# A change to a kernel

A Trainium2 kernel in Tile for eight cores. Each change is traced through the code before it is run; then its result is given, and at the end why.

## The inputs

From the reference program:

~~~python
D_MODEL = 1024
BATCH = 1
SEQ = 1024
DEPTH = 2
N_A = DEPTH // 2
N_B = DEPTH - N_A
N_META = 16
A_EXPAND = 128
A_HEADS = D_MODEL // A_EXPAND
A_DV = D_MODEL // A_HEADS
A_CHUNK = 64
B_HEADS = 16
B_HDIM = D_MODEL // B_HEADS
Q_BLOCK = 128
FG_BIAS_INIT = 2.0
D_FF = ((8 * D_MODEL // 3 + 63) // 64) * 64
CONV_W = 3
EPS = 1e-6
kernel_name = "yoco_hgrn2_fox_hybrid"
_drawn_inputs = setup_float32
def setup_float32(seed: int = 0) -> dict:
    key = jax.random.key(0)
    ks = jax.random.split(key, 16)
    D = D_MODEL
    def nrm(k, shape, scale):
        return jax.random.normal(k, shape, jnp.float32) * scale
    return {
        "x": nrm(ks[0], (BATCH, SEQ, D), 1.0),
        "meta_tokens": nrm(ks[1], (N_META, D), 1.0),
        "norm_gains": 1.0 + nrm(ks[2], (DEPTH, 4, D), 0.05),
        "a_w_in": nrm(ks[3], (N_A, D, 4 * D), D ** -0.5),
        "a_lb_logits": nrm(ks[4], (N_A + 1, D), 0.1),
        "a_head_norm": 1.0 + nrm(ks[5], (N_A, D), 0.05),
        "a_w_out": nrm(ks[6], (N_A, D, D), D ** -0.5),
        "kv_norm": 1.0 + nrm(ks[7], (D,), 0.05),
        "kv_w": nrm(ks[8], (D, 2 * D + B_HEADS), D ** -0.5),
        "fg_b": FG_BIAS_INIT + nrm(ks[9], (B_HEADS,), 0.1),
        "b_w_q": nrm(ks[10], (N_B, D, D), D ** -0.5),
        "b_w_out": nrm(ks[11], (N_B, D, D), D ** -0.5),
        "ffn_w_up": nrm(ks[12], (DEPTH, D, 2 * D_FF), D ** -0.5),
        "ffn_conv": nrm(ks[13], (DEPTH, CONV_W, 2 * D_FF), CONV_W ** -0.5),
        "ffn_w_down": nrm(ks[14], (DEPTH, D_FF, D), D_FF ** -0.5),
    }
def setup_float32(seed=0):
    import zlib
    import numpy as np
    out = dict(_drawn_inputs(seed))
    spreads = {}
    factors = {}
    for name, (base, spread) in spreads.items():
        noise = np.random.default_rng([zlib.crc32(name.encode()), seed]).standard_normal(out[name].shape)
        drawn = base * np.exp(spread * noise) if base else spread * noise
        out[name] = __import__('jax').numpy.asarray(drawn.astype(out[name].dtype))
    for name, factor in factors.items():
        out[name] = (out[name] * factor).astype(out[name].dtype)
    return out
def setup_inputs():
    return {k: jnp.asarray(v).astype(jnp.bfloat16) for k, v in setup_float32(0).items()}
~~~

## The kernel

This version passes the check below. Parts that the changes do not touch are left out, as marked.

~~~python
from concourse import mybir
import concourse.bass as bass
AF = mybir.ActivationFunctionType
OP = mybir.AluOpType
BF = mybir.dt.bfloat16
F32 = mybir.dt.float32
GROUPS = [list(range(8))]
EPS = 1e-6
NEG = -1e30
MT = (128, 128, 88)
NTOK = (66, 64)
OFF = (2, 0)
def input_shard_spec():
    c8 = ("core_a", "core_b", "hbm")
    return {
        "meta_tokens": (c8, None),
        "a_lb_logits": (None, c8),
        "a_head_norm": (None, c8),
        "fg_b": (c8,),
        "b_w_q": (None, None, c8),
    }
def kernel(tc, ins, outs):
    nc = tc.nc
    V, S, P, T, SY = nc.vector, nc.scalar, nc.gpsimd, nc.tensor, nc.sync
    out = outs[0]
    pid = nc.sync.partition_id()
    import contextlib
    es = contextlib.ExitStack()
    with es:
        cst = es.enter_context(tc.sbuf_pool(name="cst", bufs=1))
        wts = es.enter_context(tc.sbuf_pool(name="wts", bufs=1))
        act = es.enter_context(tc.sbuf_pool(name="act", bufs=1))
        wk = es.enter_context(tc.sbuf_pool(name="wk", bufs=2))
        pbig = es.enter_context(tc.psum_pool(name="pbig", bufs=2))
        pmix = es.enter_context(tc.psum_pool(name="pmix", bufs=1))
        psm = es.enter_context(tc.psum_pool(name="psm", bufs=2))
        def big():
            return pbig.tile([128, 1024], F32, name="big", tag="big")
        def mixp():
            return pmix.tile([128, 1024], F32, name="mix", tag="mix")
        def sm():
            return psm.tile([128, 512], F32, name="sm", tag="sm")
        def smb():
            return psm.tile([128, 1024], BF, name="smb", tag="sm")
        def wf(n=528, bufs=6):
            return wk.tile([128, n], F32, name="wf", tag="wf%d" % n, bufs=bufs)
        def wb(n=528, bufs=8):
            return wk.tile([128, n], BF, name="wb", tag="wb%d" % n, bufs=bufs)
        xr = []
        for w in range(2):
            t = wk.tile([128, 1024], BF, name="xr%d" % w, tag="scr", bufs=2)
            if w == 0:
                SY.dma_start(out=t[0:2, :], in_=ins["meta_tokens"][:, :])
            SY.dma_start(out=t[OFF[w]:NTOK[w], :], in_=ins["x"][0, bass.ds(pid * 64 + 512 * w, 64), :])
            xr.append(t)
        rows = cst.tile([128, 128], BF, name="rows")
        V.memset(rows[:], 0.0)
        SY.dma_start(out=rows[0:64, :], in_=ins["norm_gains"][:, :, :].rearrange("l i (k c) -> (l i k) c", c=128))
        SY.dma_start(out=rows[64:72, :], in_=ins["kv_norm"][:].rearrange("(k c) -> k c", c=128))
        SY.dma_start(out=rows[72:74, :], in_=ins["a_lb_logits"][:, :])
        SY.dma_start(out=rows[74:75, :], in_=ins["a_head_norm"][:, :])
        for half in range(2):
            for j in range(3):
                r0 = 75 + half * 18 + j * 6
                SY.dma_start(
                    out=rows[r0:r0 + 6, 0:MT[j]],
                    in_=ins["ffn_conv"][:, :, bass.ds(pid * 344 + (2752 * half + 128 * j), MT[j])].rearrange("l c n -> (l c) n"),
                )
        fgb = cst.tile([128, 2], BF, name="fgb")
        SY.dma_start(out=fgb[:], in_=ins["fg_b"][:].partition_broadcast(128))
        def load_cols(dst, src2d, c0, n):
            SY.dma_start(out=dst, in_=src2d[:, bass.ds(c0, n)].rearrange("(k p) n -> p k n", p=128))
        w_in = wts.tile([128, 8, 512], BF, name="w_in", tag="w_qkv")
        for j in (1, 3, 0, 2):
            load_cols(w_in[:, :, j * 128:(j + 1) * 128], ins["a_w_in"][0], pid * 128 + 1024 * j, 128)
        def load_wo(name, src):
            t = wts.tile([128, 8, 1024], BF, name=name, tag="w_o")
            for q in range(4):
                SY.dma_start(out=t[:, 2 * q:2 * q + 2, :], in_=src[256 * q:256 * q + 256, :].rearrange("(k p) n -> p k n", p=128))
            return t
        def load_up(l):
            t = wts.tile([128, 8, 688], BF, name="w_up%d" % l, tag="w_up")
            for half in range(2):
                load_cols(t[:, :, 344 * half:344 * half + 344], ins["ffn_w_up"][l], pid * 344 + 2752 * half, 344)
            return t
        def load_down(l):
            t = wts.tile([128, 8, 3, 1024], BF, name="w_dn%d" % l, tag="w_dn")
            src = ins["ffn_w_down"][l].rearrange("(s q) n -> q s n", q=344)
            for j in range(3):
                for hh in range(4):
                    SY.dma_start(out=t[0:MT[j], 2 * hh:2 * hh + 2, j, :], in_=src[128 * j:128 * j + MT[j], 2 * hh:2 * hh + 2, :])
            return t
        onesB = cst.tile([128, 128], BF, name="onesB")
        V.memset(onesB[:], 1.0)
        onesF = cst.tile([128, 128], F32, name="onesF")
        V.memset(onesF[:], 1.0)
        identF = cst.tile([128, 128], F32, name="identF")
        P.affine_select(out=identF[:], in_=onesF[:], pattern=[[-1, 128]], compare_op=OP.is_equal, fill=0.0, base=0, channel_multiplier=1)
        identB = cst.tile([128, 128], BF, name="identB")
        V.tensor_copy(out=identB[:], in_=identF[:])
        nhalf = cst.tile([128, 1], F32, name="nhalf")
        V.memset(nhalf[:], -0.5)
        epsc = cst.tile([128, 1], F32, name="epsc")
        V.memset(epsc[:], EPS)
        onec = cst.tile([128, 1], F32, name="onec")
        V.memset(onec[:], 1.0)
        maskA = cst.tile([128, 4, 128], BF, name="maskA")
        V.memset(maskA[:], 1.0)
        P.affine_select(out=maskA[:], in_=maskA[:], pattern=[[0, 4], [1, 128]], compare_op=OP.is_ge, fill=0.0, base=0, channel_multiplier=-1)
        V.memset(maskA[0:64, :, 64:128], 0.0)
        mscan = cst.tile([128, 528], F32, name="mscan")
        V.memset(mscan[:], 1.0)
        V.memset(mscan[:, 0:512].rearrange("p (c t) -> p c t", t=64)[:, :, 0:1], 0.0)
        V.memset(mscan[:, 512:513], 0.0)
        triU = cst.tile([128, 128], F32, name="triU")
        P.affine_select(out=triU[:], in_=onesF[:], pattern=[[1, 128]], compare_op=OP.is_ge, fill=0.0, base=0, channel_multiplier=-1)
        IS = cst.tile([128, 2, 128], BF, name="IS")
        mS = cst.tile([128, 2, 128], BF, name="mS")
        mT = cst.tile([128, 2, 128], BF, name="mT")
        V.memset(mS[:], 0.0)
        V.memset(mT[:], 0.0)
        for h in range(2):
            for e in range(2):
                sl = slice(64 * h, 64 * h + 64)
                V.tensor_copy(out=IS[sl, e, :], in_=identF[64 * e:64 * e + 64, :])
                P.affine_select(out=mS[sl, e, :], in_=mS[sl, e, :], pattern=[[-1, 128]], compare_op=OP.is_ge, fill=NEG, base=64 * e, channel_multiplier=1)
                P.affine_select(out=mT[sl, e, :], in_=mT[sl, e, :], pattern=[[1, 128]], compare_op=OP.is_ge, fill=NEG, base=-64 * e, channel_multiplier=-1)
        ps = smb()
        T.transpose(ps[:, 0:128], rows[:], identB[:])
        cols = cst.tile([128, 128], F32, name="cols")
        V.tensor_copy(out=cols[:], in_=ps[:, 0:128])
        def gcol(l, i, k):
            r = (l * 4 + i) * 8 + k
            return cols[:, r:r + 1]
        def convcol(l, tap, half, j):
            r = 75 + half * 18 + j * 6 + l * 3 + tap
            return cols[:MT[j], r:r + 1]
        V.tensor_scalar(out=cols[:, 93:111], in0=cols[:, 93:111], scalar1=0.5, scalar2=None, op0=OP.mult)
        lbt = cst.tile([128, 8], F32, name="lbt")
        V.tensor_tensor(out=lbt[:, 0:1], in0=cols[:, 72:73], in1=cols[:, 73:74], op=OP.subtract)
        S.activation(out=lbt[:, 1:2], in_=lbt[:, 0:1], func=AF.Tanh, scale=0.5)
        V.tensor_scalar(out=lbt[:, 2:3], in0=lbt[:, 1:2], scalar1=-0.25, scalar2=0.25, op0=OP.mult, op1=OP.add)
        V.tensor_scalar(out=lbt[:, 3:4], in0=lbt[:, 2:3], scalar1=-1.0, scalar2=None, op0=OP.mult)
        V.tensor_scalar(out=lbt[:, 4:5], in0=lbt[:, 2:3], scalar1=-1.0, scalar2=1.0, op0=OP.mult, op1=OP.add)
        V.tensor_scalar(out=lbt[:, 5:6], in0=cols[:, 74:75], scalar1=0.5, scalar2=None, op0=OP.mult)
        c1, c1n, c1m, hg = lbt[:, 2:3], lbt[:, 3:4], lbt[:, 4:5], lbt[:, 5:6]
        fgf = cst.tile([128, 2], F32, name="fgf")
        V.tensor_copy(out=fgf[:], in_=fgb[:])
        h = [act.tile([128, 8, NTOK[w]], F32, name="h%d" % w) for w in range(2)]
        xa = [act.tile([128, 8, 8, NTOK[w]], BF, name="xa%d" % w, tag="xa%d" % w) for w in range(2)]
        oS = [act.tile([128, 8, NTOK[w]], BF, name="oS%d" % w) for w in range(2)]
        oR = [act.tile([128, 8, NTOK[w]], BF, name="oR%d" % w) for w in range(2)]
        fS = [act.tile([128, 8, 3, NTOK[w]], BF, name="fS%d" % w) for w in range(2)]
        fR = [act.tile([128, 8, 3, NTOK[w]], BF, name="fR%d" % w) for w in range(2)]
        for w in range(2):
            P.memset(fS[w][:], 0.0)
        S_f = [act.tile([128, 128], F32, name="S_f%d" % i) for i in range(2)]
        V.memset(S_f[0][:], 0.0)
        def gather(dst, src, pat, w):
            with tc.collective(replica_groups=GROUPS, shared_outs=[dst], sems=1, stream="w%d" % w) as cc:
                (recv,) = cc.sems
                inc = cc.remote_dma_broadcast_einops(dst, src, remote_sem=recv, repeat=pat)
                cc.wait_inc(recv, inc, acquire=[dst])
        def alltoall(dst, src, pat, w):
            with tc.collective(replica_groups=GROUPS, shared_outs=[dst], sems=1, stream="w%d" % w) as cc:
                (recv,) = cc.sems
                inc = cc.remote_dma_broadcast_einops(dst, src, remote_sem=recv, rearrange=pat)
                cc.wait_inc(recv, inc, acquire=[dst])
        def rstd_bc(sq, n):
            p1 = sm()
            for k in range(8):
                T.matmul(p1[:n, 0:1], lhsT=sq[:, k, :], rhs=onesB[:, 0:1], start=(k == 0), stop=(k == 7))
            ms = wk.tile([128, 2], F32, name="ms", tag="ms", bufs=4)
            V.tensor_scalar(out=ms[:n, 0:1], in0=p1[:n, 0:1], scalar1=1.0 / 1024, scalar2=EPS, op0=OP.mult, op1=OP.add)
            P.tensor_tensor(out=ms[:n, 1:2], in0=ms[:n, 0:1], in1=nhalf[:n, :], op=OP.pow)
            p2 = sm()
            T.matmul(p2[:, 0:n], lhsT=ms[:n, 1:2].to_broadcast([n, 128]), rhs=identF[:n, 0:n], start=True, stop=True)
            return p2
        def kbc(p2, n):
            return p2[:, 0:n].unsqueeze(1).to_broadcast([128, 8, n])
        def norm_send_(w):
            n = NTOK[w]
            sq = wk.tile([128, 8, 66], BF, name="sqn", tag="sqn")[:, :, 0:n]
            S.activation(out=sq, in_=h[w][:], func=AF.Square)
            p2 = rstd_bc(sq, n)
            xh = wk.tile([128, 528], BF, name="xh", tag="xh")[:, 0:8 * n].rearrange("p (k n) -> p k n", n=n)
            V.tensor_tensor(out=xh, in0=h[w][:], in1=kbc(p2, n), op=OP.mult)
            gather(xa[w][:], xh, "R p k f -> S p R k f", w)
        def post_norm(w, mp, l, i):
            n = NTOK[w]
            sq = wk.tile([128, 8, 66], BF, name="sqn", tag="sqn")[:, :, 0:n]
            mg = wk.tile([128, 8, 66], F32, name="mg", tag="mg", bufs=3)[:, :, 0:n]
            for b in range(2):
                S.activation(out=sq[:, 4 * b:4 * b + 4, :], in_=mp[:, 512 * b:512 * b + 4 * n].rearrange("p (k n) -> p k n", n=n), func=AF.Square)
            for k in range(8):
                c0 = 512 * (k // 4) + (k % 4) * n
                S.activation(out=mg[:, k, :], in_=mp[:, c0:c0 + n], func=AF.Copy, scale=gcol(l, i, k))
            p2 = rstd_bc(sq, n)
            V.tensor_tensor(out=mg, in0=mg, in1=kbc(p2, n), op=OP.mult)
            V.tensor_tensor(out=h[w][:], in0=h[w][:], in1=mg, op=OP.add)
        def real(ap3, w):
            return ap3[:, :, OFF[w]:OFF[w] + 64]
        def stage0_(w):
            n = NTOK[w]
            pt = smb()
            for k in range(8):
                T.transpose(pt[:, k * n:(k + 1) * n], xr[w][:n, k * 128:(k + 1) * 128], identB[:n, :n])
            V.tensor_copy(out=h[w][:], in_=pt[:, 0:8 * n].rearrange("p (k n) -> p k n", n=n))
            norm_send_(w)
        def fold(wt, n0, n1, g0):
            for k in range(8):
                V.tensor_scalar(out=wt[:, k, n0:n1], in0=wt[:, k, n0:n1], scalar1=cols[:, g0 + k:g0 + k + 1], scalar2=None, op0=OP.mult)
        def proj(w, wt, c0, m, pt):
            for k in range(8):
                T.matmul(pt[:m, 0:512], lhsT=wt[:, k, c0:c0 + m], rhs=xa[w][:, :, k, OFF[w]:OFF[w] + 64], start=(k == 0), stop=(k == 7))
                if w == 0:
                    T.matmul(pt[:m, 512:528], lhsT=wt[:, k, c0:c0 + m], rhs=xa[0][:, :, k, 0:2], start=(k == 0), stop=(k == 7))
        def natural(pv, offs, w, wt, a, b, off_m, xm):
            for j in range(4):
                for k in range(8):
                    for e in range(2):
                        T.matmul(pv[64 * e:64 * e + 64, offs[j]:offs[j] + b - a], lhsT=xa[w][:, 2 * j + e, k, OFF[w]:OFF[w] + 64], rhs=wt[:, k, a:b],
                                 start=(k == 0), stop=(k == 7), skip_group_check=True)
            if w == 0:
                for k in range(8):
                    T.matmul(pv[0:16, off_m:off_m + b - a], lhsT=xm[:, k, :], rhs=wt[:, k, a:b], start=(k == 0), stop=(k == 7), skip_group_check=True)
        def meta_cols():
            xm = wk.tile([128, 8, 16], BF, name="xm")
            V.tensor_copy(out=xm[:].rearrange("p k (r t) -> p k r t", t=2), in_=xa[0][:, :, :, 0:2].rearrange("p r k t -> p k r t"))
            return xm
        Sb = {}
        state = {"s": 0}
        def stageA_(w):
            W = 528 if w == 0 else 512
# ... lines 235 to 271 left out
            vn = wk.tile([128, 640], BF, name="vn", bufs=2)
# ... lines 273 to 280 left out
            kn = wk.tile([128, 640], BF, name="kn", bufs=2)
# ... lines 282 to 293 left out
            Sw = wk.tile([128, 9, 128], BF, name="Sw", bufs=2)
            def step(pd, c0, decay, slot):
                s_in, s_out = S_f[state["s"]], S_f[1 - state["s"]]
                V.scalar_tensor_tensor(out=s_out[:], in0=s_in[:], scalar=decay, in1=pd[:, c0:c0 + 128], op0=OP.mult, op1=OP.add)
                state["s"] = 1 - state["s"]
                if slot is not None:
                    P.tensor_copy(out=slot, in_=s_out[:])
# ... lines 301 to 342 left out
        def stageC_(w, wo, l):
            n = NTOK[w]
            mp = mixp()
            for m in range(8):
                c0 = 512 * (m // 4) + (m % 4) * n
                for r in range(8):
                    T.matmul(mp[:, c0:c0 + n], lhsT=wo[:, r, m * 128:(m + 1) * 128], rhs=oR[w][:, r, :], start=(r == 0), stop=(r == 7))
            post_norm(w, mp, l, 1)
            norm_send_(w)
        halo = {}
        def stageD_(w, wu, l):
            W = 528 if w == 0 else 512
            for j in range(3):
                m = MT[j]
                y = []
                for half in range(2):
                    pu = big()
                    proj(w, wu, 344 * half + 128 * j, m, pu)
                    a = [wk.tile([128, 530], BF, name="ct", tag="ct", bufs=7) for _ in range(3)]
                    for tap in (2, 1, 0):
                        sft = 2 - tap
                        cc = convcol(l, tap, half, j)
                        eng_dve = (tap == 0 and half == 0)
                        pieces = [(16 if w == 0 else 0, 0, 512)]
                        if w == 0:
                            pieces.append((0, 512, 16))
                        for (d0, s0, ln_) in pieces:
                            if eng_dve:
                                V.tensor_scalar(out=a[tap][:m, d0 + sft:d0 + sft + ln_], in0=pu[:m, s0:s0 + ln_], scalar1=cc, scalar2=None, op0=OP.mult)
                            else:
                                S.activation(out=a[tap][:m, d0 + sft:d0 + sft + ln_], in_=pu[:m, s0:s0 + ln_], func=AF.Copy, scale=cc)
                        if sft:
                            hk = (l, j, half, tap)
                            if w == 0:
                                V.memset(a[tap][:m, 0:sft], 0.0)
                                ht = act.tile([128, 2], BF, name="halo_%d_%d_%d" % (j, half, tap), tag="halo_%d_%d_%d" % (j, half, tap))
                                V.tensor_copy(out=ht[:m, 0:sft], in_=a[tap][:m, 528:528 + sft])
                                halo[hk] = ht
                            else:
                                V.tensor_copy(out=a[tap][:m, 0:sft], in_=halo[hk][:m, 0:sft])
                    yy = wb()
                    V.tensor_tensor(out=yy[:m, :W], in0=a[2][:m, :W], in1=a[1][:m, :W], op=OP.add)
                    V.tensor_tensor(out=yy[:m, :W], in0=yy[:m, :W], in1=a[0][:m, :W], op=OP.add)
                    y.append(yy)
                th = wb()
                S.activation(out=th[:m, :W], in_=y[0][:m, :W], func=AF.Tanh, scale=0.5)
                pr = wb()
                V.tensor_tensor(out=pr[:m, :W], in0=y[0][:m, :W], in1=y[1][:m, :W], op=OP.mult)
                r0 = 16 if w == 0 else 0
                V.scalar_tensor_tensor(out=fS[w][:m, :, j, OFF[w]:OFF[w] + 64], in0=th[:m, r0:r0 + 512].rearrange("p (r t) -> p r t", t=64), scalar=1.0,
                                       in1=pr[:m, r0:r0 + 512].rearrange("p (r t) -> p r t", t=64), op0=OP.add, op1=OP.mult)
                if w == 0:
                    V.scalar_tensor_tensor(out=fS[w][:m, :, j, 0:2], in0=th[:m, 0:16].rearrange("p (r t) -> p r t", t=2), scalar=1.0,
                                           in1=pr[:m, 0:16].rearrange("p (r t) -> p r t", t=2), op0=OP.add, op1=OP.mult)
            alltoall(fR[w][:], fS[w][:], "R p S j f -> S p R j f", w)
        def stageE_(w, wd, l):
            n = NTOK[w]
            mp = mixp()
            for m in range(8):
                c0 = 512 * (m // 4) + (m % 4) * n
                for r in range(8):
                    for j in range(3):
                        T.matmul(mp[:, c0:c0 + n], lhsT=wd[:MT[j], r, j, m * 128:(m + 1) * 128], rhs=fR[w][:MT[j], r, j, :], start=(r == 0 and j == 0), stop=(r == 7 and j == 2))
            post_norm(w, mp, l, 3)
        qT = [act.tile([128, 528], BF, name="qT%d" % w) for w in range(2)]
        kT = act.tile([128, 1040], BF, name="kT")
        va = act.tile([128, 9, 2, 128], BF, name="va")
        P.memset(va[:], 1.0)
        lsum = act.tile([128, 12, 2], F32, name="lsum")
        V.memset(lsum[:, 0, :], 0.0)
        negc = act.tile([128, 9, 2], F32, name="negc")
        ncb = act.tile([128, 2, 1040], F32, name="ncb")
        m4 = [act.tile([128, 128], BF, name="m4_%d" % i) for i in range(2)]
        for t in m4:
            V.memset(t[:], 0.0)
        shr = [act.tile([128, 528], BF, name="shr%d" % w) for w in range(2)]
        def stageF_(w):
            pq = big()
            proj(w, w_kvq, 0, 128, pq)
            W = 528 if w == 0 else 512
            S.activation(out=qT[w][:, :W], in_=pq[:, :W], func=AF.Copy, scale=0.125)
            pk = big()
            proj(w, w_kvq, 128, 128, pk)
            S.activation(out=kT[:, 16 + 512 * w:528 + 512 * w], in_=pk[:, 0:512], func=AF.Copy)
            if w == 0:
                S.activation(out=kT[:, 0:16], in_=pk[:, 512:528], func=AF.Copy)
            pv = big()
            offs = [0, 130, 512, 642]
# ... lines 431 to 438 left out
            z = wk.tile([128, 5, 2], F32, name="z")
# ... lines 440 to 446 left out
            zn = wk.tile([128, 5, 2], F32, name="zn")
# ... lines 448 to 450 left out
            ez = wk.tile([128, 5, 2], F32, name="ez")
            S.activation(out=ez[:, :nt, :], in_=zn[:, :nt, :], func=AF.Exp)
            lz = wk.tile([128, 5, 2], F32, name="lz")
            S.activation(out=lz[:, :nt, :], in_=ez[:, :nt, :], func=AF.Ln, bias=onec[:])
            ls = wk.tile([128, 5, 2], F32, name="ls")
# ... lines 456 to 465 left out
            for i, j in enumerate(order):
                tg = a0 + i
                T.matmul(pc[:, 2 * tg:2 * tg + 2], lhsT=triU[:], rhs=ls[:, j, :], start=True, stop=False)
                T.matmul(pc[:, 2 * tg:2 * tg + 2], lhsT=onesF[:], rhs=lsum[:, tg, :], start=False, stop=True)
            nn = len(order)
            V.tensor_scalar(out=negc[:, a0:a0 + nn, :], in0=pc[:, 2 * a0:2 * (a0 + nn)].rearrange("p (t h) -> p t h", h=2), scalar1=-1.0, scalar2=None, op0=OP.mult)
            for hh in range(2):
                pb = big()
                if w == 0:
                    T.matmul(pb[:, 512:528], lhsT=negc[0:16, 0, hh:hh + 1].to_broadcast([16, 128]), rhs=identF[0:16, 0:16], start=True, stop=True)
                for j in range(4):
                    T.matmul(pb[:, 128 * j:128 * j + 128], lhsT=negc[:, t0 + j, hh:hh + 1].to_broadcast([128, 128]), rhs=identF[:], start=True, stop=True)
                S.activation(out=ncb[:, hh, 16 + 512 * w:528 + 512 * w], in_=pb[:, 0:512], func=AF.Copy)
                if w == 0:
                    S.activation(out=ncb[:, hh, 0:16], in_=pb[:, 512:528], func=AF.Copy)
        mrow = cst.tile([128, 1], F32, name="mrow")
        V.memset(mrow[:], 0.0)
        V.memset(mrow[0:16, :], 1.0)
        def stageG_(w):
            hs = [slice(0, 64), slice(64, 128)]
            tiles = ([-1] if w == 0 else []) + list(range(4))
            for i in tiles:
# ... lines 488 to 491 left out
                mx = wk.tile([128, 2], F32, name="mx", bufs=4)
                m4t = m4[i % 2]
                ext = [sm(), sm()] if nk > 1024 else None
                pss = [big(), big()]
                nb = [(c, min(c + 512, nk)) for c in range(0, nk, 512)]
                d0 = nk - 128 if i >= 0 else 0
                dn = 128 if i >= 0 else 16
                def dst(hh, a, b):
                    return pss[hh][:nq, a:b] if a < 1024 else ext[hh][:nq, 0:b - a]
                for hh in range(2):
# ... lines 502 to 509 left out
                for hh in range(2):
                    n1 = min(nk, 1024)
                    scr = wk.tile([128, 1024], BF, name="scr", tag="scr", bufs=2)
                    V.tensor_tensor_reduce(out=scr[:nq, 0:n1], in0=pss[hh][:nq, 0:n1], in1=ncb[:nq, hh, 0:n1], scale=1.0, scalar=NEG, op0=OP.add, op1=OP.max, accum_out=mx[:nq, hh:hh + 1])
                    if ext is not None:
                        mx2 = wk.tile([128, 2], F32, name="mx2", bufs=2)
# ... lines 516 to 524 left out
            for kt in kts:
# ... lines 526 to 530 left out
                pt2 = wk.tile([128, 2, 528], BF, name="pt2", tag="mg", bufs=3)
# ... lines 532 to 548 left out
                if pm is not None:
                    pmm = wk.tile([128, 2, 16], BF, name="pmm")
# ... lines 551 to 561 left out
            W = 528 if w == 0 else 512
# ... lines 563 to 570 left out
        def stageZ_(w):
            hb = wk.tile([128, 528], BF, name="hb", tag="xh")[:, 0:512].rearrange("p (k n) -> p k n", n=64)
# ... lines 573 to 577 left out
            ob = wk.tile([128, 528], BF, name="ob", tag="sqn")[:, 0:512]
            V.tensor_copy(out=ob, in_=pt[:, 0:512])
            og = act.tile([128, 8, 512], BF, name="og%d" % w, tag="xa%d" % w)
            gather(og[:], ob, "R p f -> S p R f", w)
            for c in range(2):
                SY.dma_start(out=out[0, 512 * w:512 * w + 512, 512 * c:512 * c + 512].rearrange("(r t) f -> t r f", t=64), in_=og[64 * c:64 * c + 64, :, :])
        def sc(fn):
            def run(w, *a):
                with nc.named_scope("%s%d" % (fn.__name__, w)):
                    return fn(w, *a)
            return run
        stage0, stageA, stageC, stageD, stageE, stageF, stageG, stageZ, norm_send = [sc(f) for f in (stage0_, stageA_, stageC_, stageD_, stageE_, stageF_, stageG_, stageZ_, norm_send_)]
        stage0(0)
        stage0(1)
        fold(w_in, 0, 512, 0)
        wo = load_wo("w_out", ins["a_w_out"][0])
        wu = load_up(0)
        wd = load_down(0)
        stageA(0)
        fold(wu, 0, 688, 16)
        stageC(0, wo, 0)
        stageA(1)
        w_kvq = wts.tile([128, 8, 386], BF, name="w_kvq", tag="w_qkv2")
        SY.dma_start(out=w_kvq[:, :, 0:128], in_=ins["b_w_q"][0].rearrange("(k p) n -> p k n", p=128))
        load_cols(w_kvq[:, :, 128:256], ins["kv_w"], pid * 128, 128)
        load_cols(w_kvq[:, :, 256:384], ins["kv_w"], pid * 128 + 1024, 128)
        load_cols(w_kvq[:, :, 384:386], ins["kv_w"], pid * 2 + 2048, 2)
        stageD(0, wu, 0)
        stageC(1, wo, 0)
        wo = load_wo("b_w_out", ins["b_w_out"][0])
        fold(w_kvq, 0, 128, 32)
        fold(w_kvq, 128, 386, 64)
        stageE(0, wd, 0)
        norm_send(0)
        stageD(1, wu, 0)
        wu = load_up(1)
        fold(wu, 0, 688, 48)
        stageF(0)
        stageE(1, wd, 0)
        norm_send(1)
        wd = load_down(1)
        stageG(0)
        stageF(1)
        stageC(0, wo, 1)
        stageG(1)
        stageD(0, wu, 1)
        stageC(1, wo, 1)
        stageE(0, wd, 1)
        stageZ(0)
        stageD(1, wu, 1)
        stageE(1, wd, 1)
        stageZ(1)
~~~

## The check

Each version is built for the chip and then run in the instruction-level simulator with its race detector on. The run must end, and the outputs must be finite and agree with the reference within bounds. A version can fail by a data race, a semaphore race, a deadlock, NaN or inf, wrong values, a read of memory that it has not written, or a refusal by the build. The simulator fills memory that was never written with NaN and refuses most reads of bytes that still belong to an earlier tile. Tile gives a tile its slot at its first write; tiles of one tag take their slots in the order in which the code first writes them, while other ready work may be reordered; a deadlock over slots is found when the kernel is built.

## Change 1, to the kernel above

~~~diff
--- before.py
+++ after.py
@@ -19,9 +19,18 @@
         "fg_b": (c8,),
         "b_w_q": (None, None, c8),
     }
+class PE:
+    def __init__(self, eng):
+        self.eng, self.last = eng, None
+    def matmul(self, *a, **k):
+        self.last = self.eng.matmul(*a, **k)
+        return self.last
+    def transpose(self, *a, **k):
+        self.last = self.eng.transpose(*a, **k)
+        return self.last
 def kernel(tc, ins, outs):
     nc = tc.nc
-    V, S, P, T, SY = nc.vector, nc.scalar, nc.gpsimd, nc.tensor, nc.sync
+    V, S, P, T, SY = nc.vector, nc.scalar, nc.gpsimd, PE(nc.tensor), nc.sync
     out = outs[0]
     pid = nc.sync.partition_id()
     import contextlib
@@ -50,46 +59,55 @@
         for w in range(2):
             t = wk.tile([128, 1024], BF, name="xr%d" % w, tag="scr", bufs=2)
             if w == 0:
-                SY.dma_start(out=t[0:2, :], in_=ins["meta_tokens"][:, :])
+                S.dma_start(out=t[0:2, :], in_=ins["meta_tokens"][:, :])
             SY.dma_start(out=t[OFF[w]:NTOK[w], :], in_=ins["x"][0, bass.ds(pid * 64 + 512 * w, 64), :])
             xr.append(t)
-        rows = cst.tile([128, 128], BF, name="rows")
-        V.memset(rows[:], 0.0)
-        SY.dma_start(out=rows[0:64, :], in_=ins["norm_gains"][:, :, :].rearrange("l i (k c) -> (l i k) c", c=128))
-        SY.dma_start(out=rows[64:72, :], in_=ins["kv_norm"][:].rearrange("(k c) -> k c", c=128))
-        SY.dma_start(out=rows[72:74, :], in_=ins["a_lb_logits"][:, :])
-        SY.dma_start(out=rows[74:75, :], in_=ins["a_head_norm"][:, :])
-        for half in range(2):
-            for j in range(3):
-                r0 = 75 + half * 18 + j * 6
-                SY.dma_start(
-                    out=rows[r0:r0 + 6, 0:MT[j]],
-                    in_=ins["ffn_conv"][:, :, bass.ds(pid * 344 + (2752 * half + 128 * j), MT[j])].rearrange("l c n -> (l c) n"),
-                )
-        fgb = cst.tile([128, 2], BF, name="fgb")
-        SY.dma_start(out=fgb[:], in_=ins["fg_b"][:].partition_broadcast(128))
+        pend = []
+        def pump(n):
+            for _ in range(min(n, len(pend))):
+                d = pend.pop(0)()
+                if T.last is not None:
+                    tc.add_manual_dep(d.ins, T.last.ins.name, mybir.DependencyInfo(mybir.DependencyClass.Sync, mybir.DependencyReason.DATA), reason="paced weight load")
         def load_cols(dst, src2d, c0, n):
-            SY.dma_start(out=dst, in_=src2d[:, bass.ds(c0, n)].rearrange("(k p) n -> p k n", p=128))
+            return SY.dma_start(out=dst, in_=src2d[:, bass.ds(c0, n)].rearrange("(k p) n -> p k n", p=128))
         w_in = wts.tile([128, 8, 512], BF, name="w_in", tag="w_qkv")
         for j in (1, 3, 0, 2):
             load_cols(w_in[:, :, j * 128:(j + 1) * 128], ins["a_w_in"][0], pid * 128 + 1024 * j, 128)
         def load_wo(name, src):
             t = wts.tile([128, 8, 1024], BF, name=name, tag="w_o")
             for q in range(4):
-                SY.dma_start(out=t[:, 2 * q:2 * q + 2, :], in_=src[256 * q:256 * q + 256, :].rearrange("(k p) n -> p k n", p=128))
+                pend.append(lambda q=q: SY.dma_start(out=t[:, 2 * q:2 * q + 2, :], in_=src[256 * q:256 * q + 256, :].rearrange("(k p) n -> p k n", p=128)))
             return t
         def load_up(l):
             t = wts.tile([128, 8, 688], BF, name="w_up%d" % l, tag="w_up")
             for half in range(2):
-                load_cols(t[:, :, 344 * half:344 * half + 344], ins["ffn_w_up"][l], pid * 344 + 2752 * half, 344)
+                for q in range(2):
+                    pend.append(lambda half=half, q=q: SY.dma_start(out=t[:, 4 * q:4 * q + 4, 344 * half:344 * half + 344],
+                                in_=ins["ffn_w_up"][l, 512 * q:512 * q + 512, bass.ds(pid * 344 + 2752 * half, 344)].rearrange("(k p) n -> p k n", p=128)))
             return t
         def load_down(l):
             t = wts.tile([128, 8, 3, 1024], BF, name="w_dn%d" % l, tag="w_dn")
             src = ins["ffn_w_down"][l].rearrange("(s q) n -> q s n", q=344)
-            for j in range(3):
-                for hh in range(4):
-                    SY.dma_start(out=t[0:MT[j], 2 * hh:2 * hh + 2, j, :], in_=src[128 * j:128 * j + MT[j], 2 * hh:2 * hh + 2, :])
+            for hh in range(4):
+                for j in range(3):
+                    pend.append(lambda j=j, hh=hh: SY.dma_start(out=t[0:MT[j], 2 * hh:2 * hh + 2, j, :], in_=src[128 * j:128 * j + MT[j], 2 * hh:2 * hh + 2, :]))
             return t
+        def load_kvq():
+            t = wts.tile([128, 8, 386], BF, name="w_kvq", tag="w_qkv2")
+            pend.append(lambda: SY.dma_start(out=t[:, :, 0:128], in_=ins["b_w_q"][0].rearrange("(k p) n -> p k n", p=128)))
+            pend.append(lambda: load_cols(t[:, :, 128:256], ins["kv_w"], pid * 128, 128))
+            pend.append(lambda: load_cols(t[:, :, 256:384], ins["kv_w"], pid * 128 + 1024, 128))
+            pend.append(lambda: load_cols(t[:, :, 384:386], ins["kv_w"], pid * 2 + 2048, 2))
+            return t
+        rows = cst.tile([128, 128], BF, name="rows")
+        rows2 = cst.tile([128, 128], BF, name="rows2")
+        V.memset(rows[:], 0.0)
+        V.memset(rows2[:], 0.0)
+        S.dma_start(out=rows[0:64, :], in_=ins["norm_gains"][:, :, :].rearrange("l i (k c) -> (l i k) c", c=128))
+        S.dma_start(out=rows[64:72, :], in_=ins["kv_norm"][:].rearrange("(k c) -> k c", c=128))
+        S.dma_start(out=rows[72:74, :], in_=ins["a_lb_logits"][:, :])
+        S.dma_start(out=rows[74:75, :], in_=ins["a_head_norm"][:, :])
+        fgb = cst.tile([128, 2], BF, name="fgb")
         onesB = cst.tile([128, 128], BF, name="onesB")
         V.memset(onesB[:], 1.0)
         onesF = cst.tile([128, 128], F32, name="onesF")
@@ -105,57 +123,69 @@
         onec = cst.tile([128, 1], F32, name="onec")
         V.memset(onec[:], 1.0)
         maskA = cst.tile([128, 4, 128], BF, name="maskA")
-        V.memset(maskA[:], 1.0)
-        P.affine_select(out=maskA[:], in_=maskA[:], pattern=[[0, 4], [1, 128]], compare_op=OP.is_ge, fill=0.0, base=0, channel_multiplier=-1)
-        V.memset(maskA[0:64, :, 64:128], 0.0)
         mscan = cst.tile([128, 528], F32, name="mscan")
-        V.memset(mscan[:], 1.0)
-        V.memset(mscan[:, 0:512].rearrange("p (c t) -> p c t", t=64)[:, :, 0:1], 0.0)
-        V.memset(mscan[:, 512:513], 0.0)
         triU = cst.tile([128, 128], F32, name="triU")
-        P.affine_select(out=triU[:], in_=onesF[:], pattern=[[1, 128]], compare_op=OP.is_ge, fill=0.0, base=0, channel_multiplier=-1)
         IS = cst.tile([128, 2, 128], BF, name="IS")
         mS = cst.tile([128, 2, 128], BF, name="mS")
         mT = cst.tile([128, 2, 128], BF, name="mT")
-        V.memset(mS[:], 0.0)
-        V.memset(mT[:], 0.0)
-        for h in range(2):
-            for e in range(2):
-                sl = slice(64 * h, 64 * h + 64)
-                V.tensor_copy(out=IS[sl, e, :], in_=identF[64 * e:64 * e + 64, :])
-                P.affine_select(out=mS[sl, e, :], in_=mS[sl, e, :], pattern=[[-1, 128]], compare_op=OP.is_ge, fill=NEG, base=64 * e, channel_multiplier=1)
-                P.affine_select(out=mT[sl, e, :], in_=mT[sl, e, :], pattern=[[1, 128]], compare_op=OP.is_ge, fill=NEG, base=-64 * e, channel_multiplier=-1)
-        ps = smb()
-        T.transpose(ps[:, 0:128], rows[:], identB[:])
         cols = cst.tile([128, 128], F32, name="cols")
-        V.tensor_copy(out=cols[:], in_=ps[:, 0:128])
+        cols2 = cst.tile([128, 128], F32, name="cols2")
+        lbt = cst.tile([128, 8], F32, name="lbt")
+        c1, c1n, c1m, hg = lbt[:, 2:3], lbt[:, 3:4], lbt[:, 4:5], lbt[:, 5:6]
+        fgf = cst.tile([128, 2], F32, name="fgf")
         def gcol(l, i, k):
             r = (l * 4 + i) * 8 + k
             return cols[:, r:r + 1]
         def convcol(l, tap, half, j):
-            r = 75 + half * 18 + j * 6 + l * 3 + tap
-            return cols[:MT[j], r:r + 1]
-        V.tensor_scalar(out=cols[:, 93:111], in0=cols[:, 93:111], scalar1=0.5, scalar2=None, op0=OP.mult)
-        lbt = cst.tile([128, 8], F32, name="lbt")
-        V.tensor_tensor(out=lbt[:, 0:1], in0=cols[:, 72:73], in1=cols[:, 73:74], op=OP.subtract)
-        S.activation(out=lbt[:, 1:2], in_=lbt[:, 0:1], func=AF.Tanh, scale=0.5)
-        V.tensor_scalar(out=lbt[:, 2:3], in0=lbt[:, 1:2], scalar1=-0.25, scalar2=0.25, op0=OP.mult, op1=OP.add)
-        V.tensor_scalar(out=lbt[:, 3:4], in0=lbt[:, 2:3], scalar1=-1.0, scalar2=None, op0=OP.mult)
-        V.tensor_scalar(out=lbt[:, 4:5], in0=lbt[:, 2:3], scalar1=-1.0, scalar2=1.0, op0=OP.mult, op1=OP.add)
-        V.tensor_scalar(out=lbt[:, 5:6], in0=cols[:, 74:75], scalar1=0.5, scalar2=None, op0=OP.mult)
-        c1, c1n, c1m, hg = lbt[:, 2:3], lbt[:, 3:4], lbt[:, 4:5], lbt[:, 5:6]
-        fgf = cst.tile([128, 2], F32, name="fgf")
-        V.tensor_copy(out=fgf[:], in_=fgb[:])
+            r = half * 18 + j * 6 + l * 3 + tap
+            return cols2[:MT[j], r:r + 1]
+        def consts1():
+            ps = smb()
+            T.transpose(ps[:, 0:128], rows[:], identB[:])
+            V.tensor_copy(out=cols[:], in_=ps[:, 0:128])
+            V.tensor_tensor(out=lbt[:, 0:1], in0=cols[:, 72:73], in1=cols[:, 73:74], op=OP.subtract)
+            S.activation(out=lbt[:, 1:2], in_=lbt[:, 0:1], func=AF.Tanh, scale=0.5)
+            V.tensor_scalar(out=lbt[:, 2:3], in0=lbt[:, 1:2], scalar1=-0.25, scalar2=0.25, op0=OP.mult, op1=OP.add)
+            V.tensor_scalar(out=lbt[:, 3:4], in0=lbt[:, 2:3], scalar1=-1.0, scalar2=None, op0=OP.mult)
+            V.tensor_scalar(out=lbt[:, 4:5], in0=lbt[:, 2:3], scalar1=-1.0, scalar2=1.0, op0=OP.mult, op1=OP.add)
+            V.tensor_scalar(out=lbt[:, 5:6], in0=cols[:, 74:75], scalar1=0.5, scalar2=None, op0=OP.mult)
+            V.memset(maskA[:], 1.0)
+            P.affine_select(out=maskA[:], in_=maskA[:], pattern=[[0, 4], [1, 128]], compare_op=OP.is_ge, fill=0.0, base=0, channel_multiplier=-1)
+            V.memset(maskA[0:64, :, 64:128], 0.0)
+            V.memset(mscan[:], 1.0)
+            V.memset(mscan[:, 0:512].rearrange("p (c t) -> p c t", t=64)[:, :, 0:1], 0.0)
+            V.memset(mscan[:, 512:513], 0.0)
+            for w in range(2):
+                V.memset(fS[w][:, :, 2, :], 0.0)
+            V.memset(S_f[0][:], 0.0)
+        def consts2():
+            for half in range(2):
+                for j in range(3):
+                    r0 = half * 18 + j * 6
+                    SY.dma_start(out=rows2[r0:r0 + 6, 0:MT[j]], in_=ins["ffn_conv"][:, :, bass.ds(pid * 344 + (2752 * half + 128 * j), MT[j])].rearrange("l c n -> (l c) n"))
+            SY.dma_start(out=fgb[:], in_=ins["fg_b"][:].partition_broadcast(128))
+        def consts3():
+            ps = smb()
+            T.transpose(ps[:, 0:128], rows2[:], identB[:])
+            V.tensor_copy(out=cols2[:], in_=ps[:, 0:128])
+            V.tensor_scalar(out=cols2[:, 18:36], in0=cols2[:, 18:36], scalar1=0.5, scalar2=None, op0=OP.mult)
+            V.tensor_copy(out=fgf[:], in_=fgb[:])
+            P.affine_select(out=triU[:], in_=onesF[:], pattern=[[1, 128]], compare_op=OP.is_ge, fill=0.0, base=0, channel_multiplier=-1)
+            V.memset(mS[:], 0.0)
+            V.memset(mT[:], 0.0)
+            for h in range(2):
+                for e in range(2):
+                    sl = slice(64 * h, 64 * h + 64)
+                    V.tensor_copy(out=IS[sl, e, :], in_=identF[64 * e:64 * e + 64, :])
+                    P.affine_select(out=mS[sl, e, :], in_=mS[sl, e, :], pattern=[[-1, 128]], compare_op=OP.is_ge, fill=NEG, base=64 * e, channel_multiplier=1)
+                    P.affine_select(out=mT[sl, e, :], in_=mT[sl, e, :], pattern=[[1, 128]], compare_op=OP.is_ge, fill=NEG, base=-64 * e, channel_multiplier=-1)
         h = [act.tile([128, 8, NTOK[w]], F32, name="h%d" % w) for w in range(2)]
         xa = [act.tile([128, 8, 8, NTOK[w]], BF, name="xa%d" % w, tag="xa%d" % w) for w in range(2)]
         oS = [act.tile([128, 8, NTOK[w]], BF, name="oS%d" % w) for w in range(2)]
         oR = [act.tile([128, 8, NTOK[w]], BF, name="oR%d" % w) for w in range(2)]
         fS = [act.tile([128, 8, 3, NTOK[w]], BF, name="fS%d" % w) for w in range(2)]
         fR = [act.tile([128, 8, 3, NTOK[w]], BF, name="fR%d" % w) for w in range(2)]
-        for w in range(2):
-            P.memset(fS[w][:], 0.0)
         S_f = [act.tile([128, 128], F32, name="S_f%d" % i) for i in range(2)]
-        V.memset(S_f[0][:], 0.0)
         def gather(dst, src, pat, w):
             with tc.collective(replica_groups=GROUPS, shared_outs=[dst], sems=1, stream="w%d" % w) as cc:
                 (recv,) = cc.sems
@@ -178,26 +208,33 @@
             return p2
         def kbc(p2, n):
             return p2[:, 0:n].unsqueeze(1).to_broadcast([128, 8, n])
-        def norm_send_(w):
+        def norm_send_(w, g0=None):
             n = NTOK[w]
-            sq = wk.tile([128, 8, 66], BF, name="sqn", tag="sqn")[:, :, 0:n]
-            S.activation(out=sq, in_=h[w][:], func=AF.Square)
-            p2 = rstd_bc(sq, n)
-            xh = wk.tile([128, 528], BF, name="xh", tag="xh")[:, 0:8 * n].rearrange("p (k n) -> p k n", n=n)
-            V.tensor_tensor(out=xh, in0=h[w][:], in1=kbc(p2, n), op=OP.mult)
-            gather(xa[w][:], xh, "R p k f -> S p R k f", w)
+            with tc.high_priority():
+                sq = wk.tile([128, 8, 66], BF, name="sqn", tag="sqn")[:, :, 0:n]
+                S.activation(out=sq, in_=h[w][:], func=AF.Square)
+                src = h[w][:]
+                if g0 is not None:
+                    src = wk.tile([128, 8, 66], F32, name="mg", tag="mg", bufs=3)[:, :, 0:n]
+                    V.tensor_tensor(out=src, in0=h[w][:], in1=cols[:, g0:g0 + 8].unsqueeze(2).to_broadcast([128, 8, n]), op=OP.mult)
+                p2 = rstd_bc(sq, n)
+                xh = wk.tile([128, 528], BF, name="xh", tag="xh")[:, 0:8 * n].rearrange("p (k n) -> p k n", n=n)
+                V.tensor_tensor(out=xh, in0=src, in1=kbc(p2, n), op=OP.mult)
+                gather(xa[w][:], xh, "R p k f -> S p R k f", w)
         def post_norm(w, mp, l, i):
             n = NTOK[w]
-            sq = wk.tile([128, 8, 66], BF, name="sqn", tag="sqn")[:, :, 0:n]
-            mg = wk.tile([128, 8, 66], F32, name="mg", tag="mg", bufs=3)[:, :, 0:n]
-            for b in range(2):
-                S.activation(out=sq[:, 4 * b:4 * b + 4, :], in_=mp[:, 512 * b:512 * b + 4 * n].rearrange("p (k n) -> p k n", n=n), func=AF.Square)
-            for k in range(8):
-                c0 = 512 * (k // 4) + (k % 4) * n
-                S.activation(out=mg[:, k, :], in_=mp[:, c0:c0 + n], func=AF.Copy, scale=gcol(l, i, k))
-            p2 = rstd_bc(sq, n)
-            V.tensor_tensor(out=mg, in0=mg, in1=kbc(p2, n), op=OP.mult)
-            V.tensor_tensor(out=h[w][:], in0=h[w][:], in1=mg, op=OP.add)
+            with tc.high_priority():
+                sq = wk.tile([128, 8, 66], BF, name="sqn", tag="sqn")[:, :, 0:n]
+                mg = wk.tile([128, 8, 66], F32, name="mg", tag="mg", bufs=3)[:, :, 0:n]
+                for b in range(2):
+                    S.activation(out=sq[:, 4 * b:4 * b + 4, :], in_=mp[:, 512 * b:512 * b + 4 * n].rearrange("p (k n) -> p k n", n=n), func=AF.Square)
+                g0 = (l * 4 + i) * 8
+                for b in range(2):
+                    V.tensor_tensor(out=mg[:, 4 * b:4 * b + 4, :], in0=mp[:, 512 * b:512 * b + 4 * n].rearrange("p (k n) -> p k n", n=n),
+                                    in1=cols[:, g0 + 4 * b:g0 + 4 * b + 4].unsqueeze(2).to_broadcast([128, 4, n]), op=OP.mult)
+                p2 = rstd_bc(sq, n)
+                V.tensor_tensor(out=mg, in0=mg, in1=kbc(p2, n), op=OP.mult)
+                V.tensor_tensor(out=h[w][:], in0=h[w][:], in1=mg, op=OP.add)
         def real(ap3, w):
             return ap3[:, :, OFF[w]:OFF[w] + 64]
         def stage0_(w):
@@ -215,6 +252,8 @@
                 T.matmul(pt[:m, 0:512], lhsT=wt[:, k, c0:c0 + m], rhs=xa[w][:, :, k, OFF[w]:OFF[w] + 64], start=(k == 0), stop=(k == 7))
                 if w == 0:
                     T.matmul(pt[:m, 512:528], lhsT=wt[:, k, c0:c0 + m], rhs=xa[0][:, :, k, 0:2], start=(k == 0), stop=(k == 7))
+                if k in (3, 7):
+                    pump(1)
         def natural(pv, offs, w, wt, a, b, off_m, xm):
             for j in range(4):
                 for k in range(8):
@@ -347,6 +386,8 @@
                 c0 = 512 * (m // 4) + (m % 4) * n
                 for r in range(8):
                     T.matmul(mp[:, c0:c0 + n], lhsT=wo[:, r, m * 128:(m + 1) * 128], rhs=oR[w][:, r, :], start=(r == 0), stop=(r == 7))
+                if m % 2:
+                    pump(1)
             post_norm(w, mp, l, 1)
             norm_send_(w)
         halo = {}
@@ -403,18 +444,23 @@
                 for r in range(8):
                     for j in range(3):
                         T.matmul(mp[:, c0:c0 + n], lhsT=wd[:MT[j], r, j, m * 128:(m + 1) * 128], rhs=fR[w][:MT[j], r, j, :], start=(r == 0 and j == 0), stop=(r == 7 and j == 2))
+                pump(1)
             post_norm(w, mp, l, 3)
+        mrow = cst.tile([128, 1], F32, name="mrow")
+        def consts4():
+            P.memset(va[:], 1.0)
+            V.memset(lsum[:, 0, :], 0.0)
+            for t in m4:
+                V.memset(t[:], 0.0)
+            V.memset(mrow[:], 0.0)
+            V.memset(mrow[0:16, :], 1.0)
         qT = [act.tile([128, 528], BF, name="qT%d" % w) for w in range(2)]
         kT = act.tile([128, 1040], BF, name="kT")
         va = act.tile([128, 9, 2, 128], BF, name="va")
-        P.memset(va[:], 1.0)
         lsum = act.tile([128, 12, 2], F32, name="lsum")
-        V.memset(lsum[:, 0, :], 0.0)
         negc = act.tile([128, 9, 2], F32, name="negc")
         ncb = act.tile([128, 2, 1040], F32, name="ncb")
         m4 = [act.tile([128, 128], BF, name="m4_%d" % i) for i in range(2)]
-        for t in m4:
-            V.memset(t[:], 0.0)
         shr = [act.tile([128, 528], BF, name="shr%d" % w) for w in range(2)]
         def stageF_(w):
             pq = big()
@@ -478,9 +524,6 @@
                 S.activation(out=ncb[:, hh, 16 + 512 * w:528 + 512 * w], in_=pb[:, 0:512], func=AF.Copy)
                 if w == 0:
                     S.activation(out=ncb[:, hh, 0:16], in_=pb[:, 512:528], func=AF.Copy)
-        mrow = cst.tile([128, 1], F32, name="mrow")
-        V.memset(mrow[:], 0.0)
-        V.memset(mrow[0:16, :], 1.0)
         def stageG_(w):
             hs = [slice(0, 64), slice(64, 128)]
             tiles = ([-1] if w == 0 else []) + list(range(4))
@@ -589,34 +632,33 @@
         stage0, stageA, stageC, stageD, stageE, stageF, stageG, stageZ, norm_send = [sc(f) for f in (stage0_, stageA_, stageC_, stageD_, stageE_, stageF_, stageG_, stageZ_, norm_send_)]
         stage0(0)
         stage0(1)
+        consts1()
+        consts2()
         fold(w_in, 0, 512, 0)
         wo = load_wo("w_out", ins["a_w_out"][0])
         wu = load_up(0)
         wd = load_down(0)
         stageA(0)
-        fold(wu, 0, 688, 16)
+        consts3()
         stageC(0, wo, 0)
         stageA(1)
-        w_kvq = wts.tile([128, 8, 386], BF, name="w_kvq", tag="w_qkv2")
-        SY.dma_start(out=w_kvq[:, :, 0:128], in_=ins["b_w_q"][0].rearrange("(k p) n -> p k n", p=128))
-        load_cols(w_kvq[:, :, 128:256], ins["kv_w"], pid * 128, 128)
-        load_cols(w_kvq[:, :, 256:384], ins["kv_w"], pid * 128 + 1024, 128)
-        load_cols(w_kvq[:, :, 384:386], ins["kv_w"], pid * 2 + 2048, 2)
+        w_kvq = load_kvq()
+        consts4()
         stageD(0, wu, 0)
         stageC(1, wo, 0)
         wo = load_wo("b_w_out", ins["b_w_out"][0])
+        stageE(0, wd, 0)
+        norm_send(0)
         fold(w_kvq, 0, 128, 32)
         fold(w_kvq, 128, 386, 64)
-        stageE(0, wd, 0)
-        norm_send(0)
         stageD(1, wu, 0)
         wu = load_up(1)
-        fold(wu, 0, 688, 48)
         stageF(0)
         stageE(1, wd, 0)
         norm_send(1)
         wd = load_down(1)
         stageG(0)
+        pump(99)
         stageF(1)
         stageC(0, wo, 1)
         stageG(1)
~~~

### Trace

1. Hunks in order.
 - `PE` wraps `nc.tensor` and keeps the last matmul or transpose in `T.last`.
 - The meta-token and `rows` loads move to the scalar queue.
 - `pend`/`pump` defer the weight DMAs into tags `w_o`, `w_up`, `w_dn` and `w_qkv2`.
 - `rows2`/`cols2` take over the conv taps.
 - Constants move into `consts1` to `consts4`.
 - The `fS` memset shrinks to plane 2.
 - `norm_send_` gains `g0`, and it and `post_norm` run under `tc.high_priority()`; `post_norm` replaces eight scalar copies by two vector multiplies.
 - `proj`, `stageC_` and `stageE_` pump.
 - The call list drops `fold(wu, 0, 688, 16)` and `fold(wu, 0, 688, 48)`, moves the `w_kvq` folds, and adds `pump(99)`.

2. Closures. `load_wo` appends `lambda q=q: ...` with `t` and `src` local to each call. `load_up` binds `half=half, q=q`, and `load_down` binds `j=j, hh=hh`. No loop variable is bound late. The up pieces cover k rows 0:4 and 4:8, both 344-column halves, from rows 512q to 512q+511: the same bytes as before. The down pieces only change order.

3. Does every weight get its DMA, in code order, before its first read? The projections of `stageA_` are partly left out (lines 235 to 271), so their number is not printed. The queue starts as 4 (wo) + 4 (up) + 12 (down) = 20.
 - With three `proj` calls, `stageA(0)` pumps 6: all of wo and two of up.
 - `stageC(0)` first reads wo, already issued, then pumps at m = 1, 3, 5, 7: up is finished and two of down issued.
 - `stageA(1)` pumps 6, leaving 4 of down; `load_kvq` appends 4, giving 8.
 - `stageD(0)` makes 3 x 2 `proj` calls, 12 pumps, so the list empties.
 With two projections per `stageA_` the sums are 4, 4, 4, then 8 + 4 = 12 pending, which `stageD(0)` also empties exactly. The printed stages leave room; one projection alone would fall short, but nothing printed shows that.

4. Later loads. `load_wo("b_w_out")` appends 4 after `stageC(1)`, and `stageE(0)` pumps 8, so all 4 go out after the last read of the old `w_o` tile. `load_up(1)` appends 4 after `stageD(1)`; `stageF(0)` has two printed `proj` calls, 4 pumps, so it empties. `load_down(1)` appends 12 after `stageE(1)`, and `pump(99)` flushes whatever remains before `stageF(1)`. The `w_kvq` folds stand after `stageE(0)`, when all four kvq DMAs have been issued, and before `stageF(0)`. Each first read has its write in front of it.

5. Can the paced DMA close a cycle? `tc.add_manual_dep(d.ins, T.last.ins.name, ...)` names the newest tensor instruction, already traced. Taken as the DMA waiting on it, the matmul named by a pump in `proj`, `stageC_` or `stageE_` reads weights popped earlier, or `w_in`, loaded without pacing; `pump(99)` names one of `stageG(0)`, already traced too. At k = 3 of `stageD(0)`'s first `proj`, the popped piece is a `w_dn` or `w_kvq` piece, not `w_up`. A sync-queue DMA held behind it is a later weight load or the final output store, which no earlier matmul needs. No cycle appears.

6. Constants. `consts1()` runs after both `stage0` calls. `stage0_` and `norm_send_` with `g0=None` read `xr`, `identB`, `identF`, `onesB` and `nhalf`, all still written at the top. `fold(w_in, 0, 512, 0)` reads `cols` after `consts1`. `maskA`, `mscan`, `lbt` and `S_f[0]` are set before `stageA(0)`. `consts3` precedes the first `convcol` read, and `consts4` precedes `stageF(0)`. Uses of `IS` in left-out lines are not visible; the `mS`/`mT` masks with fill `NEG` fit attention, which is later.

7. Tap indices. The largest `r` is 18 + 12 + 3 + 2 = 35, and `consts3` halves columns 18:36, the old 93:111 shifted by 75. `rows2` is zeroed whole before six 6-row loads, so its transpose reads no unwritten byte. The move is consistent.

8. `fS`. For j = 0 and 1, m = 128, and columns OFF to OFF+63 are written for all r; with w = 0, columns 0:2 are written too, making 66 of 66. With w = 1, 64 of 64. For j = 2, rows 88:127 keep the zeros of `fS[w][:, :, 2, :]`. The all-to-all source is fully written.

9. `post_norm` operands. `in0` is PSUM fp32, `in1` is SBUF `cols` broadcast, and the output is SBUF `mg`. One PSUM tensor input is inside the limit the Trainium skill's PSUM page gives for a VectorE instruction. Gain columns g0+4b to g0+4b+3 match k = 4b to 4b+3. The scalar-engine squares and these multiplies read the same `mp` banks; the Tile tracker serializes a same-bank pair within a tensor.

10. Which line now applies the FFN pre-norm gain? Before, `fold(wu, 0, 688, 16)` multiplied the up weight by `cols` 16:24, that is (0*4+2)*8, layer 0 gain 2; the fold at 48 did the same for layer 1. Both are gone. The evident replacement is `if g0 is not None:` in `norm_send_`. Its callers: `stage0_` ends with `norm_send_(w)`; `stageC_`, seen as context in the diff, still ends with `norm_send_(w)` right after `post_norm(w, mp, l, 1)`; the main list has `norm_send(0)` and `norm_send(1)`. No caller passes `g0`. The branch is dead and `src` is `h[w][:]`.

11. Is the gain recovered further on? `stageD_` runs `proj(w, wu, ...)` on raw `w_up` and the gathered `xa`, with only `convcol` scales after it, which depend on output channel. A gain per input channel cannot be restored there. `post_norm(w, mp, l, 3)` uses gain 3. So `norm_gains[:, 2]` does not act.

12. Size. The gains are 1 + 0.05 times a normal draw, `spreads` being empty. Dropping them changes each up output by about 5 percent of its spread, and the gated product of two such halves by roughly 7 to 8 percent. The post-norm rescales that to about unit size before it enters `h`, once per layer. With a residual of about 2.2 rms, the output error comes near 5 percent rms, well above bfloat16 rounding, and the first layer's part spreads through attention. Everything stays finite.

13. Weighing. The riskiest new accesses, reads of deferred weights, close on the counts of steps 3 and 4 as far as the lines show. The missing gain occurs on every schedule and on all eight cores. The forecast is finite wrong values, the remaining doubt being the width of the bounds and the hidden projection count.

Verdict before the run: it gives wrong values (chance of passing: 12 in 100).

### Result

The version was refused by the build.

~~~text
ValueError: Not enough space for pool "wk" with 53.4375 kb per partition, max_allocated=0 in MemoryType.SB. There was 53.375 kb per partition left
Pool allocated at kernel.py:54
~~~

## Trying a fix

The build stops while reserving SBUF: pool "wk" needs 53.4375 kb per partition and 53.375 kb is left, so 0.0625 kb, or 64 bytes, is missing. The diff adds no larger tile to "wk": the new `src` shares tag "mg" at its old size. It adds `rows2` (128 bf16, 256 bytes) and `cols2` (128 fp32, 512 bytes) to "cst", which takes 768 bytes from what "wk" may use. A repair must return at least 64 bytes. `convcol` reads no column of `cols2` above 35, so 36 columns need 144 bytes and return over 350, leaving "wk" and its buffer counts alone. Separately, steps 10 and 11 show the FFN gain dropped: `stageC_` must pass `g0`, namely (l * 4 + 2) * 8, giving 16 and 48.

~~~diff
--- before.py
+++ after.py
@@ -130,5 +130,5 @@
         mT = cst.tile([128, 2, 128], BF, name="mT")
         cols = cst.tile([128, 128], F32, name="cols")
-        cols2 = cst.tile([128, 128], F32, name="cols2")
+        cols2 = cst.tile([128, 36], F32, name="cols2")
         lbt = cst.tile([128, 8], F32, name="lbt")
         c1, c1n, c1m, hg = lbt[:, 2:3], lbt[:, 3:4], lbt[:, 4:5], lbt[:, 5:6]
@@ -168,5 +168,5 @@
             ps = smb()
             T.transpose(ps[:, 0:128], rows2[:], identB[:])
-            V.tensor_copy(out=cols2[:], in_=ps[:, 0:128])
+            V.tensor_copy(out=cols2[:], in_=ps[:, 0:36])
             V.tensor_scalar(out=cols2[:, 18:36], in0=cols2[:, 18:36], scalar1=0.5, scalar2=None, op0=OP.mult)
             V.tensor_copy(out=fgf[:], in_=fgb[:])
@@ -390,5 +390,5 @@
                     pump(1)
             post_norm(w, mp, l, 1)
-            norm_send_(w)
+            norm_send_(w, (l * 4 + 2) * 8)
         halo = {}
         def stageD_(w, wu, l):
~~~

The 64 missing bytes are covered several times over, even if the 144-byte tile is padded to 160. The scaled copy in `norm_send_` takes a slot of tag "mg" at its existing size, after the "mg" tile of `post_norm` has had its last use, so it adds no space and no slot cycle. The remaining risk is what the build error hid: the manual dependencies of the paced loads, and constants that left-out lines may read early. Passing is likelier than not. Chance of passing: 80 in 100.

The patched version passed the check.

The run confirms that the patched version builds and passes, though not on a chip. The patch cures the shortage by shrinking `cols2` to the columns it needs, and gives up nothing of the change. `cols`, whose printed reads end at column 74, could likely have been cut instead. The `g0` hunk restores the lost gain, but no run tested it alone, so neither the fault's visibility in the check nor its size is measured.

## Why change 1 failed

The deciding rule is that the reservations of all SBUF pools open at the same time must fit together in a partition. It comes from the message. What protected these lines before the change was slack: the passing kernel had 704 bytes to spare. Deferring the constants gave nothing back, because their tiles in `cst`, with `bufs=1`, stay reserved wherever they are written.

The second fault has its own rule, which rests on the code: a gain per input channel has to be applied before or inside the projection that sums over those channels. The two removed folds of `wu` had done so.

On a chip. The build refuses this version, so no program exists and nothing reaches a chip.

The trace in hindsight. No step visited the space total. Step 1 listed `rows2`/`cols2` as taking over the taps, and step 7 checked their indices and zeroing but never their 768 bytes.

The printed lines do not show every tile of `wk`, so its size has to come from the message; the rest can be summed. With each tile padded to 32 bytes, `cst` adds to 8480 bytes after the change, `wts` to 90912 and the printed `act` tiles to 58784. With the message's 54720 for `wk` that is 212896 in all, 96 below 208 KiB. The Trainium skill's SBUF page gives usable space as about 208 KiB, so no such margin could be trusted. By these sums, if the left-out lines add no tile to `cst`, `wts` or `act`, the message puts the real room 160 bytes below 208 KiB.

Steps 10 and 11 found a true second fault, and the patched version mends it. Its size in step 12 was not run. Step 13 ranked it first, although a refusal by the build precedes any value.

To carry over. When a change adds tiles to a `bufs=1` pool of a nearly full kernel, add every SBUF pool open with it in bytes with padding, even for a few hundred bytes. Do this before weighing faults that need a run.
